# A change to a kernel

A Trainium2 kernel in Tile for eight cores. Each change is traced through the code before it is run; then its result is given, and at the end why.

## The inputs

From the reference program:

~~~python
D_MODEL = 2048
BATCH = 1
SEQ = 256
DEPTH = 1
PLE_DIM = 256
D_FF = ((8 * D_MODEL // 3 + 255) // 256) * 256
MIX_WIDTH = D_MODEL
GDN_HEAD_DIM = 128
GDN_WIDTH = MIX_WIDTH // 2
GDN_HEADS = GDN_WIDTH // GDN_HEAD_DIM
SSM_HEAD_DIM = 64
SSM_WIDTH = MIX_WIDTH - GDN_WIDTH
SSM_HEADS = SSM_WIDTH // SSM_HEAD_DIM
SSM_GROUPS = 2
SSM_STATE = 128
CONV_K = 4
CHUNK = 64
EPS = 1e-6
GDN_QKV_DIM = 3 * GDN_WIDTH
SSM_XBC_DIM = SSM_WIDTH + 2 * SSM_GROUPS * SSM_STATE
IN_SIZES = (GDN_QKV_DIM, GDN_WIDTH, GDN_HEADS, GDN_HEADS, SSM_WIDTH, SSM_XBC_DIM, SSM_HEADS)
IN_DIM = sum(IN_SIZES)
IN_SPLITS = tuple(int(s) for s in np.cumsum(IN_SIZES)[:-1])
kernel_name = 'hybrid_gdn_ssd_macaron_block'
~~~

The reference program's inputs, by name, type and shape, before any split over the cores:

~~~text
x: bfloat16 [1, 256, 2048]
p: bfloat16 [1, 1, 256, 256]
ffn1_norm: bfloat16 [1, 2048]
ffn1_w_gate: bfloat16 [1, 2048, 5632]
ffn1_w_up: bfloat16 [1, 2048, 5632]
ffn1_w_down: bfloat16 [1, 5632, 2048]
mix_norm: bfloat16 [1, 2048]
w_in: bfloat16 [1, 2048, 6688]
gdn_conv_w: bfloat16 [1, 4, 3072]
gdn_a_log: bfloat16 [1, 8]
gdn_dt_bias: bfloat16 [1, 8]
gdn_out_norm: bfloat16 [1, 128]
ssm_conv_w: bfloat16 [1, 4, 1536]
ssm_conv_b: bfloat16 [1, 1536]
ssm_a_log: bfloat16 [1, 16]
ssm_dt_bias: bfloat16 [1, 16]
ssm_d: bfloat16 [1, 16]
ssm_out_norm: bfloat16 [1, 1024]
w_out: bfloat16 [1, 2048, 2048]
ffn2_norm: bfloat16 [1, 2048]
ffn2_w_gate: bfloat16 [1, 2048, 5632]
ffn2_w_up: bfloat16 [1, 2048, 5632]
ffn2_w_down: bfloat16 [1, 5632, 2048]
ple_norm: bfloat16 [1, 2048]
ple_w_gate: bfloat16 [1, 2048, 2048]
ple_w_proj: bfloat16 [1, 256, 2048]
ple_post_norm: bfloat16 [1, 2048]
final_norm: bfloat16 [2048]
~~~

## The kernel

This version passes the check below.

~~~python
import concourse.bass as bass
from concourse import mybir
C = ("core_a", "core_b", "hbm")
BF = mybir.dt.bfloat16
F32 = mybir.dt.float32
I32 = mybir.dt.int32
ALU = mybir.AluOpType
ACT = mybir.ActivationFunctionType
G = [list(range(8))]
EPS = 1e-6
def input_shard_spec():
    return {
        "ffn1_w_gate": (None, None, C),
        "ffn1_w_up": (None, None, C),
        "ffn1_w_down": (None, C, None),
        "ffn2_w_gate": (None, None, C),
        "ffn2_w_up": (None, None, C),
        "ffn2_w_down": (None, C, None),
        "ple_w_gate": (None, None, C),
        "ple_w_proj": (None, None, C),
        "gdn_a_log": (None, C),
        "gdn_dt_bias": (None, C),
        "ssm_a_log": (None, C),
        "ssm_dt_bias": (None, C),
        "ssm_d": (None, C),
        "ssm_out_norm": (None, C),
    }
def kernel(tc, ins, outs):
    nc = tc.nc
    pools = []
    def pool(name, bufs=1, psum=False):
        p = (tc.psum_pool if psum else tc.sbuf_pool)(name=name, bufs=bufs)
        pools.append(p)
        return p.__enter__()
    cst = pool("cst")
    wp = pool("wp")
    act = pool("act")
    wk = pool("wk", bufs=2)
    w1 = pool("w1", bufs=1)
    acc = pool("acc", bufs=3, psum=True)
    sma = pool("sma", bufs=3, psum=True)
    smb = pool("smb", bufs=2, psum=True)
    half = [0]
    tf = pool("tf", bufs=3)
    bg = pool("bg", bufs=4)
    def accp(shape=(128, 512), dt=F32):
        return acc.tile(list(shape), dt, name="accp")
    def smp(shape=(128, 512), dt=F32):
        return (sma, smb)[half[0]].tile(list(shape), dt, name=f"smp{half[0]}")
    mm = nc.tensor.matmul
    nc.scalar.preload_act_table_set("natural_log_exp_and_others")
    V = nc.vector
    S = nc.scalar
    P = nc.gpsimd
    bias = cst.tile([128, 4], F32, name="bias")
    for i, v in enumerate((1.0, EPS, 128.0 * EPS * EPS)):
        V.memset(bias[:, i:i + 1], v)
    one, eps, eps2 = (bias[:, i:i + 1] for i in range(3))
    def rsq(out, in_, alpha, beta=eps):
        S.activation(out, in_, ACT.Ln, scale=alpha, bias=beta)
        S.activation(out, out, ACT.Exp, scale=-0.5)
    def sigmoid(out, in_, final=None, scale=None):
        n = out.shape[0]
        if scale is None:
            V.tensor_scalar(out=out, in0=in_, scalar1=-43.0, scalar2=None, op0=ALU.max)
        else:
            V.tensor_scalar(out=out, in0=in_, scalar1=scale, scalar2=-43.0, op0=ALU.mult, op1=ALU.max)
        S.activation(out, out, ACT.Exp, scale=-1.0)
        S.activation(out, out, ACT.Ln, bias=one[0:n])
        S.activation(out if final is None else final, out, ACT.Exp, scale=-1.0)
    wca = cst.tile([128, 6, 256], BF, name="wca")
    def load_wca(i, n):
        src = ins[n][:] if n == "final_norm" else ins[n][0]
        return nc.sync.dma_start(out=wca[:, i, :], in_=src.rearrange("(c f) -> c f", f=256).unsqueeze(1).to_broadcast([8, 16, 256]))
    wq, wdmas, consts = [], [], []
    def wload(out, in_):
        wq.append((out, in_))
    depth = [3]
    gate = [None, 0]
    def issue(n, after=None):
        if after:
            gate[:] = [after, depth[0]]
        for _ in range(min(n, len(wq))):
            out, in_ = wq.pop(0)
            d = nc.sync.dma_start(out=out, in_=in_)
            deps = [w.ins.name for w in wdmas[-depth[0]:][:1]] if len(wdmas) >= depth[0] else []
            if gate[1]:
                gate[1] -= 1
                deps.append(gate[0])
            for dep in deps:
                tc.add_manual_dep(d.ins, dep, mybir.DependencyInfo(mybir.DependencyClass.Sync, mybir.DependencyReason.DATA), reason="pace")
            wdmas.append(d)
            if len(wdmas) > 2:
                for _ in range(2):
                    if consts:
                        d = consts.pop(0)()
                        if gate[1]:
                            tc.add_manual_dep(d.ins, gate[0], mybir.DependencyInfo(mybir.DependencyClass.Sync, mybir.DependencyReason.DATA), reason="pace")
    def load_gu(l):
        tiles = []
        g, u = ins[f"ffn{l}_w_gate"][0], ins[f"ffn{l}_w_up"][0]
        t0 = wp.tile([128, 16, 512], BF, name="gu0")
        t1 = wp.tile([128, 16, 896], BF, name="gu1")
        def load(t, c, src, o, n, kk):
            for k in range(0, 16, kk):
                wload(t[:, k:k + kk, c:c + n], src[k * 128:(k + kk) * 128, o:o + n].rearrange("(k p) f -> p k f", p=128))
        load(t0, 0, g, 0, 256, 8)
        load(t0, 256, u, 0, 256, 8)
        load(t1, 0, g, 256, 448, 4)
        load(t1, 512, u, 256, 384, 4)
        load(t1, 448, u, 640, 64, 8)
        return [t0, t1]
    def load_down(l):
        t = wp.tile([128, 6, 2048], BF, name="wd")
        d = ins[f"ffn{l}_w_down"][0]
        for k in range(5):
            wload(t[:, k, :], d[k * 128:(k + 1) * 128, :])
        wload(t[0:64, 5, :], d[640:704, :])
        return t
    gu1 = load_gu(1)
    wd1 = load_down(1)
    pid_s = nc.sync.partition_id()
    xo = act.tile([128, 2, 256], BF, name="xo")
    for h in range(2):
        nc.sync.dma_start(out=xo[:, h, :],
                          in_=ins["x"][0, bass.ds(pid_s * 16 + h * 128, 16), :].rearrange("a (c f) -> c a f", f=256))
    load_wca(0, "ffn1_norm")
    issue(2)
    rows2 = cst.tile([32, 128], BF, name="rows2")
    cb = cst.tile([1, 3, 128], BF, name="cb")
    sc = cst.tile([128, 8], BF, name="sc")
    p_in = act.tile([128, 2, 256], BF, name="p_in", tag="t_p")
    wpj = wk.tile([128, 2, 256], BF, name="wpj", tag="sg")
    gs = pid_s // 4
    hsl, gsl = bass.ds(pid_s * 128, 128), bass.ds(gs * 128, 128)
    scw = ins["ssm_conv_w"][0]
    D = nc.sync.dma_start
    consts += [
        lambda: D(out=p_in[:], in_=ins["p"][0, 0].rearrange("(h p) f -> p h f", p=128)),
        lambda: D(out=wpj[:], in_=ins["ple_w_proj"][0].rearrange("(k p) f -> p k f", p=128)),
    ]
    for c0, n, w in ((0, "gdn_a_log", 1), (1, "ssm_a_log", 2), (3, "gdn_dt_bias", 1), (4, "ssm_dt_bias", 2), (6, "ssm_d", 2)):
        consts.append(lambda c0=c0, n=n, w=w: D(out=sc[:, c0:c0 + w], in_=ins[n][0:1, :].to_broadcast([128, w])))
    consts += [
        lambda: load_wca(4, "ple_post_norm"),
        lambda: load_wca(1, "mix_norm"),
        lambda: D(out=rows2[12:16, :], in_=scw[:, hsl]),
        lambda: D(out=rows2[24:25, :], in_=ins["ssm_out_norm"][:, :]),
        lambda: D(out=rows2[25:26, :], in_=ins["gdn_out_norm"][:, :]),
    ]
    for s_ in range(3):
        consts.append(lambda s_=s_: D(out=rows2[s_ * 4:s_ * 4 + 4, :], in_=ins["gdn_conv_w"][0][:, s_ * 1024:(s_ + 1) * 1024][:, hsl]))
    for s_ in range(2):
        consts.append(lambda s_=s_: D(out=rows2[16 + s_ * 4:20 + s_ * 4, :], in_=scw[:, 1024 + s_ * 256:1280 + s_ * 256][:, gsl]))
    consts += [
        lambda: D(out=cb[0:1, 0, :], in_=ins["ssm_conv_b"][:, hsl]),
        lambda: D(out=cb[0:1, 1, :], in_=ins["ssm_conv_b"][:, 1024:1280][:, gsl]),
        lambda: D(out=cb[0:1, 2, :], in_=ins["ssm_conv_b"][:, 1280:1536][:, gsl]),
        lambda: load_wca(2, "ffn2_norm"),
        lambda: load_wca(3, "ple_norm"),
        lambda: load_wca(5, "final_norm"),
    ]
    win = wp.tile([128, 16, 1056], BF, name="win", tag="win")
    W = ins["w_in"][0]
    wcols = [(0, pid_s * 128), (1, pid_s * 128 + 1024), (2, pid_s * 128 + 2048), (3, pid_s * 128 + 5136),
             (4, gs * 128 + 6160), (5, gs * 128 + 6416), (7, pid_s * 128 + 4112), (6, pid_s * 128 + 3072)]
    wload(win[:, :, 1024:1040], W[:, 4096:4112].rearrange("(k p) f -> p k f", p=128))
    wload(win[:, :, 1040:1056], W[:, 6672:6688].rearrange("(k p) f -> p k f", p=128))
    for i, o in wcols:
        for k in (0, 8):
            wload(win[:, k:k + 8, i * 128:(i + 1) * 128],
                  W[k * 128:(k + 8) * 128, bass.ds(o, 128)].rearrange("(k p) f -> p k f", p=128))
    wo = wp.tile([128, 2, 2048], BF, name="wo")
    for i in range(2):
        wload(wo[:, i, :], ins["w_out"][0][bass.ds(pid_s * 128 + i * 1024, 128), :])
    gu2 = load_gu(2)
    wd2 = load_down(2)
    wpl = wp.tile([128, 16, 256], BF, name="wpl", tag="win")
    for k in (0, 8):
        wload(wpl[:, k:k + 8, :], ins["ple_w_gate"][0][k * 128:(k + 8) * 128, :].rearrange("(k p) f -> p k f", p=128))
    identf = cst.tile([128, 128], F32, name="identf")
    V.memset(identf[:], 1.0)
    P.affine_select(out=identf[:], in_=identf[:], pattern=[[-1, 128]], compare_op=ALU.is_equal, fill=0.0, base=0, channel_multiplier=1)
    e16 = cst.tile([128, 16], F32, name="e16")
    V.tensor_reduce(out=e16[:], in_=identf[:].rearrange("p (r a) -> p a r", a=16), axis=mybir.AxisListType.X, op=ALU.add)
    e16f = cst.tile([128, 8, 16], F32, name="e16f")
    V.tensor_copy(e16f[:], e16[:].unsqueeze(1).to_broadcast([128, 8, 16]))
    ident = cst.tile([128, 128], BF, name="ident")
    V.tensor_copy(ident[:], identf[:])
    sel = cst.tile([128, 8, 8, 16], BF, name="sel")
    def late_constants1():
        V.memset(rows2[:], 0.0)
        V.memset(sel[:], 0.0)
        V.memset(ones[:], 1.0)
        V.memset(onesf[:], 1.0)
        V.memset(msk[:], 1.0)
        V.memset(cin[:, :, 0:3], 0.0)
        V.memset(bia4[:], 0.0)
        for c in range(8):
            V.tensor_copy(sel[:, c, c, :], e16[:])
        V.memset(um[:], 1.0)
        P.affine_select(out=um[:], in_=um[:], pattern=[[1, 128]], compare_op=ALU.is_ge, fill=0.0, base=0, channel_multiplier=-1)
        V.tensor_scalar(out=mneg[:, 0, :], in0=um[:], scalar1=-1.0, scalar2=1e30, op0=ALU.add, op1=ALU.mult)
        V.tensor_scalar(out=mneg[:, 1, :], in0=um[:], scalar1=1e30, scalar2=None, op0=ALU.mult)
        for i, n in ((0, 16), (1, 32), (2, 64)):
            nb = 128 // n
            P.affine_select(out=msk[:, i, :], in_=msk[:, i, :], pattern=[[-n, nb], [0, n]], compare_op=ALU.is_ge, fill=0.0, base=0, channel_multiplier=1)
            P.affine_select(out=msk[:, i, :], in_=msk[:, i, :], pattern=[[n, nb], [0, n]], compare_op=ALU.is_ge, fill=0.0, base=n - 1, channel_multiplier=-1)
        for i in (3, 2, 1):
            V.tensor_sub(msk[:, i, :], msk[:, i, :], msk[:, i - 1, :])
    def late_constants2():
        for j, o in ((0, pid_v), (1, pid_v * 2 + 16), (2, pid_v * 2 + 17)):
            V.tensor_copy(selm[:, j:j + 1], identf[0:32, bass.ds(o, 1)])
        V.tensor_scalar(out=selm[:, 3:4], in0=identf[0:32, bass.ds(pid_v + 8, 1)], scalar1=-1.0, scalar2=None, op0=ALU.mult)
        ps = smp((128, 32), BF)
        nc.tensor.transpose(ps[:], rows2[:], ident[0:32, 0:32])
        V.tensor_copy(pc[:], ps[:])
        for i in range(24):
            P.tensor_scalar(out=dg[:, i, :], in0=ident[:], scalar1=pc[:, i:i + 1], scalar2=0.0, op0=ALU.mult, op1=ALU.add)
        V.tensor_copy(scf[:], sc[:])
        V.tensor_copy(bia4[:, 0:3], sc[:, 3:6])
        S.activation(nega[:], scf[:, 0:3], ACT.Exp)
        V.tensor_scalar(out=nega[:], in0=nega[:], scalar1=-1.0, scalar2=None, op0=ALU.mult)
        for r in range(2):
            V.tensor_copy(dsk[r * 64:(r + 1) * 64, :], scf[r * 64:(r + 1) * 64, 6 + r:7 + r])
    ones = cst.tile([128, 128], BF, name="ones")
    onesf = cst.tile([1, 128], F32, name="onesf")
    um = cst.tile([128, 128], F32, name="um")
    mneg = cst.tile([128, 2, 128], F32, name="mneg")
    msk = cst.tile([128, 4, 128], BF, name="msk")
    selm = cst.tile([32, 4], F32, name="selm")
    pc = cst.tile([128, 32], F32, name="pc")
    dg = cst.tile([128, 24, 128], BF, name="dg")
    scf = cst.tile([128, 8], F32, name="scf")
    bia4 = cst.tile([128, 4], F32, name="bia4")
    nega = cst.tile([128, 3], F32, name="nega")
    dsk = cst.tile([128, 1], F32, name="dsk")
    cin = cst.tile([128, 6, 259], BF, name="cin")
    def bcast(out, in_, stream, **pat):
        with tc.collective(replica_groups=G, shared_outs=[out], sems=1, stream=stream) as cc:
            cc.remote_dma_broadcast_einops(out, in_, remote_sem=cc.sems[0], **pat)
            cc.wait_inc(cc.sems[0], 16, acquire=[out])
    def val(g):
        while True:
            try:
                next(g)
            except StopIteration as e:
                return e.value
    def sumsq(h_ap, n=1):
        ss = wk.tile([128, n], F32, name=f"ss{n}")
        for i in range(n):
            junk = wk.tile([128, 256], BF, name="junk")
            S.activation(junk[:], h_ap if n == 1 else h_ap[:, i, :], ACT.Square, accum_out=ss[:, i:i + 1])
        yield
        pt = smp((128, n))
        mm(pt[:], e16f[:].rearrange("p r a -> p (r a)"), ss[:], start=True, stop=True)
        rstd = wk.tile([128, n], F32, name=f"rstd{n}")
        rsq(rstd[:], pt[:], 1.0 / 2048)
        return rstd
    last = [None]
    def norm_ag(hc, ni, h, dst):
        rstd = val(sumsq(hc))
        y = wk.tile([128, 256], BF, name="y")
        V.scalar_tensor_tensor(out=y[:], in0=hc, scalar=rstd[:], in1=wca[:, ni, :], op0=ALU.mult, op1=ALU.mult)
        yield
        half[0] = h
        pt = smp((128, 2, 128), BF)
        for hh in range(2):
            nc.tensor.transpose(pt[:, hh, :], y[:, hh * 128:(hh + 1) * 128], ident[:])
        own = wk.tile([128, 16, 16], BF, name="own")
        last[0] = V.tensor_copy(own[:].rearrange("p (c hh) a -> p hh c a", hh=2), pt[:].rearrange("p hh (c a) -> p hh c a", a=16))
        bcast(dst[:, h], own[:], "AB"[h], repeat="R p k a -> S p R k a")
    def norm_ag2(hc, ni, dst):
        rstd = val(sumsq(hc, 2))
        own = wk.tile([128, 2, 16, 16], BF, name="own2", tag="dec")
        for h in range(2):
            y = wk.tile([128, 256], BF, name="y")
            V.scalar_tensor_tensor(out=y[:], in0=hc[:, h, :], scalar=rstd[:, h:h + 1], in1=wca[:, ni, :], op0=ALU.mult, op1=ALU.mult)
            pt = smp((128, 2, 128), BF)
            for hh in range(2):
                nc.tensor.transpose(pt[:, hh, :], y[:, hh * 128:(hh + 1) * 128], ident[:])
            cp = V.tensor_copy(own[:, h].rearrange("p (c hh) a -> p hh c a", hh=2), pt[:].rearrange("p hh (c a) -> p hh c a", a=16))
            bcast(dst[:, h], own[:, h], "AB"[h], repeat="R p k a -> S p R k a")
        return cp
    def ffn(gu, yT, halves, hid, fts):
        h0, n = halves[0], len(halves)
        N = 128 * n
        tsl = slice(h0 * 128, h0 * 128 + N)
        def rhs(kt):
            if n == 2:
                return yT[:, :, :, kt, :].rearrange("p h r a -> p (h r) a")
            return yT[:, h0, :, kt, :]
        for ft in fts:
            t, o, uo = (gu[0], ft * 128, 256 + ft * 128) if ft < 2 else (gu[1], (ft - 2) * 128, 256 + ft * 128)
            if ft < 5:
                pgu = accp((128, 2, N)) if n == 1 else accp((128, 2, 256))
                for s in range(2):
                    c = uo if s else o
                    if n == 2 and ft == 0 and s == 0:
                        for hv in range(2):
                            for kt in range(16):
                                mm(pgu[:, s, hv * 128:(hv + 1) * 128], t[:, kt, c:c + 128], yT[:, hv, :, kt, :], start=kt == 0, stop=kt == 15)
                    else:
                        for kt in range(16):
                            mm(pgu[:, s, :], t[:, kt, c:c + 128], rhs(kt), start=kt == 0, stop=kt == 15)
                    if s == 0:
                        yield
                pg, pu, M = pgu[:, 0, :], pgu[:, 1, :], 128
            else:
                pgu = accp((128, N))
                for kt in range(16):
                    mm(pgu[:], t[:, kt, 384:512], rhs(kt), start=kt == 0, stop=kt == 15)
                pg, pu, M = pgu[0:64, :], pgu[64:128, :], 64
            th = tf.tile([128, 256], F32, name="th", tag="tf")
            sigmoid(th[0:M, 0:N], pg)
            V.tensor_tensor(out=th[0:M, 0:N], in0=th[0:M, 0:N], in1=pg, op=ALU.mult)
            V.tensor_tensor(out=hid[0:M, ft, tsl], in0=th[0:M, 0:N], in1=pu, op=ALU.mult)
            yield
    def partial(h, n, ops, part):
        po = accp()
        for i, (l, r) in enumerate(ops):
            mm(po[:], l, r, start=i == 0, stop=i == len(ops) - 1)
        if n % 2:
            last[0] = V.tensor_copy(part[:, n * 512:(n + 1) * 512], po[:])
        else:
            S.copy(part[:, n * 512:(n + 1) * 512], po[:])
    def send(part, rc, c, h):
        bcast(rc[:, c], part[:, c], "AB"[h], rearrange="R (S a) f -> S (R a) f")
    def new_part():
        return bg.tile([128, 2048], BF, name="part", tag="big")
    def reduce_norm(rc, scale, hold, hnew, ni, h, dst):
        half[0] = h
        pr = smp((128, 256))
        for c in range(8):
            mm(pr[:], sel[:, c].rearrange("p c a -> p (c a)"), rc[:, c * 256:(c + 1) * 256], start=c == 0, stop=c == 7)
        V.scalar_tensor_tensor(out=hnew, in0=pr[:], scalar=scale, in1=hold, op0=ALU.mult, op1=ALU.add)
        yield
        half[0] = h
        yield from norm_ag(hnew, ni, h, dst)
    def warm(n):
        pw = accp()
        for _ in range(n):
            mm(pw[:], ident[:], wd2[:, 0, 0:512], start=True, stop=True)
    def run(g):
        for _ in g:
            pass
    un = act.tile([128, 2, 256], F32, name="un")
    ur = act.tile([128, 2, 256], BF, name="ur", tag="t_p")
    def ple1():
        pT = wk.tile([128, 2, 2, 128], BF, name="pT", tag="dec")
        pt = smp((128, 2, 2, 128), BF)
        for k in range(2):
            for h in range(2):
                nc.tensor.transpose(pt[:, k, h, :], p_in[:, h, k * 128:(k + 1) * 128], ident[:])
        V.tensor_copy(pT[:], pt[:])
        yield
        uo = wk.tile([128, 2, 256], BF, name="uo", tag="dec")
        pu = smp((128, 2, 256))
        for h in range(2):
            for k in range(2):
                mm(pu[:, h, :], pT[:, k, h, :], wpj[:, k, :], start=k == 0, stop=k == 1)
        S.copy(uo[:], pu[:])
        bcast(ur[:], uo[:], "B", rearrange="R (S a) h f -> S (R a) h f")
    def ple2():
        ru = yield from sumsq(ur[:], 2)
        for h in range(2):
            V.scalar_tensor_tensor(out=un[:, h, :], in0=ur[:, h, :], scalar=ru[:, h:h + 1], in1=wca[:, 4, :], op0=ALU.mult, op1=ALU.mult)
    Sg = act.tile([128, 128], BF, name="Sg")
    Ss = act.tile([128, 128], BF, name="Ss")
    h2 = act.tile([128, 2, 256], F32, name="h2")
    st = [{}, {}]
    h1 = act.tile([128, 2, 256], F32, name="h13")
    yT2 = act.tile([128, 2, 8, 16, 16], BF, name="yTb")
    def scalars(h):
        pz = smp((32, 128))
        for kt in range(16):
            mm(pz[:], win[:, kt, 1024:1056], yT2[:, h, :, kt, :], start=kt == 0, stop=kt == 15)
            if kt == 7:
                yield
        abT = w1.tile([32, 128], F32, name="abT")
        V.tensor_copy(abT[:], pz[:])
        yield
        pab = smp((128, 4))
        mm(pab[:], abT[:], selm[:], start=True, stop=True)
        yield
        xi = wk.tile([128, 4], F32, name="xi")
        V.tensor_tensor(out=xi[:], in0=pab[:], in1=bia4[:], op=ALU.add)
        sp = wk.tile([128, 4], F32, name="sp")
        V.scalar_tensor_tensor(out=sp[:], in0=xi[:], scalar=-1.0, in1=xi[:], op0=ALU.mult, op1=ALU.min)
        S.activation(sp[:], sp[:], ACT.Exp)
        S.activation(sp[:], sp[:], ACT.Ln, bias=one)
        V.scalar_tensor_tensor(out=sp[:], in0=xi[:], scalar=0.0, in1=sp[:], op0=ALU.max, op1=ALU.add)
        bet = wk.tile([128, 1], F32, name="bet")
        S.activation(bet[:], sp[:, 3:4], ACT.Exp, scale=-1.0)
        g3 = wk.tile([128, 3], F32, name="g3")
        V.tensor_tensor(out=g3[:], in0=sp[:, 0:3], in1=nega[:], op=ALU.mult)
        g3b = tf.tile([128, 3, 128], F32, name="g3b", tag="tf")
        V.tensor_copy(g3b[:], g3[:].unsqueeze(2).to_broadcast([128, 3, 128]))
        pgc = smp((128, 4, 128))
        for r in range(3):
            mm(pgc[:, r, :], g3b[:, r, :], um[:], start=True, stop=True)
        mm(pgc[:, 3, 0:3], um[:], g3[:], start=True, stop=True)
        yield
        gc = wk.tile([128, 3], F32, name="gc")
        V.tensor_copy(gc[:], pgc[:, 3, 0:3])
        aT = tf.tile([128, 4, 128], F32, name="aT", tag="tf")
        for r, q, m in ((3, 0, 1), (0, 0, 0), (1, 1, 0), (2, 2, 0)):
            V.scalar_tensor_tensor(out=aT[:, r, :], in0=pgc[:, q, :], scalar=gc[:, q:q + 1], in1=mneg[:, m, :], op0=ALU.subtract, op1=ALU.add)
        dec = wk.tile([128, 4, 128], BF, name="dec")
        S.activation(dec[:, 3, :], aT[:, 3, :], ACT.Exp, scale=-1.0)
        S.activation(dec[:, 0:3, :], aT[:, 0:3, :], ACT.Exp)
        ex = wk.tile([128, 3], F32, name="ex")
        eR = None
        if h == 0:
            V.tensor_tensor(out=ex[:], in0=pgc[:, 0:3, 127], in1=gc[:], op=ALU.subtract)
            S.activation(ex[:], ex[:], ACT.Exp)
        else:
            S.activation(ex[:], gc[:], ACT.Exp)
            eR = w1.tile([128, 3, 128], BF, name="eR")
            S.activation(eR[:], pgc[:, 0:3, :], ACT.Exp)
        st[h].update(dt=sp, bet=bet, dec=dec, ex=ex, eR=eR)
    def proj(h, b):
        pp = accp((128, 3, 128))
        for i in range(3):
            f = b * 3 + i
            for kt in range(16):
                mm(pp[:, i, :], win[:, kt, f * 128:(f + 1) * 128], yT2[:, h, :, kt, :], start=kt == 0, stop=kt == 15)
                if kt % 8 == 7:
                    yield
        S.copy(cin[:, b * 3:b * 3 + 3, 3 + h * 128:131 + h * 128], pp[:])
    def conv(h, b):
        pcv = smp((128, 3, 128))
        for i in range(3):
            f = b * 3 + i
            for t in range(4):
                mm(pcv[:, i, :], dg[:, f * 4 + t, :], cin[:, f, h * 128 + t:h * 128 + t + 128], start=t == 0, stop=t == 3 and b == 0)
            if b == 1:
                mm(pcv[:, i, :], cb[0:1, i, :], ones[0:1, :], start=False, stop=True)
            if i < 2:
                yield
        th = tf.tile([128, 3, 128], F32, name="thc", tag="tf")
        sigmoid(th[:], pcv[:])
        o = wk.tile([128, 3, 128], BF, name=f"s2{b}")
        V.tensor_tensor(out=o[:], in0=th[:], in1=pcv[:], op=ALU.mult)
        st[h]["AB"[b]] = o
        yield
    def gates(h):
        pz = accp((128, 2, 128))
        for i in (1, 0):
            for kt in range(16):
                mm(pz[:, i, :], win[:, kt, (6 + i) * 128:(7 + i) * 128], yT2[:, h, :, kt, :], start=kt == 0, stop=kt == 15)
                if kt % 8 == 7:
                    yield
        sg = wk.tile([128, 2, 128], F32, name="sg", tag="sg")
        sigmoid(sg[:], pz[:])
        V.tensor_tensor(out=sg[:], in0=sg[:], in1=pz[:], op=ALU.mult)
        st[h]["sg"] = sg
    def gdn1(h):
        d = st[h]
        sA, dec, ex, bet = d["A"], d["dec"], d["ex"], d["bet"]
        sq = wk.tile([128, 2, 128], BF, name="sq")
        V.tensor_tensor(out=sq[:, 1, :], in0=sA[:, 1, :], in1=sA[:, 1, :], op=ALU.mult)
        pn = smp((128, 1))
        mm(pn[:], sq[:, 1, :], ones[:, 0:1], start=True, stop=True)
        pk = smp((128, 2, 128))
        mm(pk[:], sA[:, 1, :], sA[:, 0:2, :], start=True, stop=True)
        pT2 = (accp if h else smp)((128, 2, 128), BF)
        nc.tensor.transpose(pT2[:, 0, :], sA[:, 1, :], ident[:])
        nc.tensor.transpose(pT2[:, 1, :], sA[:, 2, :], ident[:])
        yield
        rk = wk.tile([128, 1], F32, name="rk")
        rsq(rk[:], pn[:], 1.0)
        beta = wk.tile([128, 2], F32, name="beta")
        V.tensor_scalar(out=beta[:, 0:1], in0=bet[:], scalar1=rk[:], scalar2=rk[:], op0=ALU.mult, op1=ALU.mult)
        L = wk.tile([128, 128], BF, name="L")
        V.scalar_tensor_tensor(out=L[:], in0=pk[:, 1, :], scalar=beta[:, 0:1], in1=dec[:, 3, :], op0=ALU.mult, op1=ALU.mult)
        V.tensor_scalar(out=beta[:, 1:2], in0=bet[:], scalar1=rk[:], scalar2=None, op0=ALU.mult)
        d.update(sq=sq, beta=beta, L=L, pk=pk, pT2=pT2)
    def gdn2(h):
        d = st[h]
        sA, dec, ex, beta, sq, pk = d["A"], d["dec"], d["ex"], d["beta"], d["sq"], d["pk"]
        QT = wk.tile([128, 128], BF, name="QT")
        V.tensor_tensor(out=QT[:], in0=pk[:, 0, :], in1=dec[:, 0, :], op=ALU.mult)
        pT2 = d["pT2"]
        kd = wk.tile([128, 128], BF, name="kd")
        if h == 0:
            V.tensor_scalar(out=kd[:], in0=pT2[:, 0, :], scalar1=ex[:, 0:1], scalar2=None, op0=ALU.mult)
        else:
            V.tensor_scalar(out=kd[:], in0=pT2[:, 0, :], scalar1=ex[:, 0:1], scalar2=beta[:, 0:1], op0=ALU.mult, op1=ALU.mult)
        vb = wk.tile([128, 128], BF, name="vb")
        V.tensor_scalar(out=vb[:], in0=pT2[:, 1, :], scalar1=beta[:, 1:2], scalar2=None, op0=ALU.mult)
        V.scalar_tensor_tensor(out=sq[:, 0, :], in0=sA[:, 0, :], scalar=128.0 * 128.0 * EPS, in1=sA[:, 0, :], op0=ALU.mult, op1=ALU.mult)
        d.update(QT=QT, kd=kd, vb=vb)
        if h == 1:
            qd = w1.tile([128, 128], BF, name="qd")
            V.tensor_tensor(out=qd[:], in0=sA[:, 0, :], in1=d["eR"][:, 0, :], op=ALU.mult)
            d["qd"] = qd
    def ssm1(h):
        d = st[h]
        sB, dec, ex, dt, sg = d["B"], d["dec"], d["ex"], d["dt"], d["sg"]
        pT2 = smp((128, 2, 128), BF)
        nc.tensor.transpose(pT2[:, 0, :], sB[:, 0, :], ident[:])
        if h == 0:
            nc.tensor.transpose(pT2[:, 1, :], sB[:, 1, :], ident[:])
        xt = wk.tile([128, 2, 64], BF, name="xt")
        V.tensor_copy(xt[:].rearrange("p r f -> p (r f)"), pT2[:, 0, :])
        if h == 0:
            Bt = w1.tile([128, 128], BF, name="Bt")
            V.tensor_copy(Bt[:], pT2[:, 1, :])
            xd = w1.tile([128, 2, 64], BF, name="xd")
            for r in range(2):
                V.tensor_scalar(out=xd[:, r, :], in0=pT2[:, 0, r * 64:(r + 1) * 64], scalar1=ex[:, 1 + r:2 + r], scalar2=dt[:, 1 + r:2 + r], op0=ALU.mult, op1=ALU.mult)
        pcb = smp((128, 128))
        mm(pcb[:], sB[:, 1, :], sB[:, 2, :], start=True, stop=True)
        yield
        M = wk.tile([128, 2, 128], BF, name="M")
        for r in range(2):
            V.scalar_tensor_tensor(out=M[:, r, :], in0=dec[:, 1 + r, :], scalar=dt[:, 1 + r:2 + r], in1=pcb[:], op0=ALU.mult, op1=ALU.mult)
        py = smp((128, 128))
        if h == 1:
            Cd = w1.tile([128, 2, 128], BF, name="Cd")
            V.tensor_tensor(out=Cd[:], in0=d["eR"][:, 1:3, :], in1=sB[:, 2, :].unsqueeze(1).to_broadcast([128, 2, 128]), op=ALU.mult)
        for r in range(2):
            rr = slice(r * 64, (r + 1) * 64)
            mm(py[rr, :], xt[:, r, :], M[:, r, :], start=True, stop=h == 0)
            if h == 1:
                mm(py[rr, :], Ss[:, rr], Cd[:, r, :], start=False, stop=True)
        if h == 0:
            pst = smp((128, 128))
            mm(pst[:], Bt[:], xd[:].rearrange("p r f -> p (r f)"), start=True, stop=True)
            S.copy(Ss[:], pst[:])
        yield
        yo = wk.tile([128, 128], F32, name="yo")
        V.scalar_tensor_tensor(out=yo[:], in0=sB[:, 0, :], scalar=dsk[:], in1=py[:], op0=ALU.mult, op1=ALU.add)
        V.tensor_tensor(out=yo[:], in0=yo[:], in1=sg[:, 1, :], op=ALU.mult)
        y2 = wk.tile([128, 128], BF, name="y2")
        S.activation(y2[:], yo[:], ACT.Square)
        pyy = smp((1, 128))
        mm(pyy[:], ones[:, 0:1], y2[:], start=True, stop=True)
        sr = w1.tile([1, 128], F32, name="sr")
        V.tensor_copy(sr[:], pyy[:])
        qa = bg.tile([1, 8, 128], F32, name="qa", tag="big")
        bcast(qa[:], sr[:], "AB"[h], repeat="R p f -> S p R f")
        d.update(yo=yo, qa=qa)
        yield
    def ssm2(h):
        d = st[h]
        yo, qa = d["yo"], d["qa"]
        gq = w1.tile([1, 128], F32, name="gq")
        V.tensor_reduce(out=gq[:], in_=qa[:, bass.ds((pid_v // 4) * 4, 4), :].rearrange("p r f -> p f r"), axis=mybir.AxisListType.X, op=ALU.add)
        prs = smp((128, 128))
        mm(prs[:], onesf[:], gq[:], start=True, stop=True)
        rs = tf.tile([128, 128], F32, name="rs", tag="tf")
        rsq(rs[:], prs[:], 1.0 / 512)
        yS = wk.tile([128, 128], BF, name="yS")
        V.scalar_tensor_tensor(out=yS[:], in0=yo[:], scalar=pc[:, 24:25], in1=rs[:], op0=ALU.mult, op1=ALU.mult)
        d["yS"] = yS
        yield
    def inverse(h):
        d = st[h]
        L = d["L"]
        pP = smp((128, 128), BF)
        nc.tensor.transpose(pP[:], L[:], ident[:])
        yield
        PP = wk.tile([128, 2, 128], BF, name=f"PP{h}")
        V.tensor_tensor(out=PP[:, 1, :], in0=L[:], in1=msk[:, 0, :], op=ALU.mult)
        V.tensor_tensor(out=PP[:, 0, :], in0=pP[:], in1=msk[:, 0, :], op=ALU.mult)
        pq = smp((128, 4, 128))
        mm(pq[:, 2, :], PP[:, 1, :], PP[:, 0, :], start=True, stop=True)
        mm(pq[:, 3, :], PP[:, 0, :], PP[:, 1, :], start=True, stop=True)
        yield
        X = wk.tile([128, 2, 128], BF, name=f"X{h}")
        V.tensor_tensor(out=X[:], in0=ident[:].unsqueeze(1).to_broadcast([128, 2, 128]), in1=PP[:], op=ALU.subtract)
        PP = wk.tile([128, 2, 128], BF, name=f"PP{h}")
        V.tensor_copy(PP[:], pq[:, 2:4, :])
        Lm = wk.tile([128, 3, 128], BF, name="Lm")
        for k in range(3):
            pq = smp((128, 4, 128))
            if k < 2:
                mm(pq[:, 2, :], PP[:, 1, :], PP[:, 0, :], start=True, stop=True)
                mm(pq[:, 3, :], PP[:, 0, :], PP[:, 1, :], start=True, stop=True)
            mm(pq[:, 0, :], X[:, 1, :], PP[:, 0, :], start=True, stop=True)
            mm(pq[:, 1, :], PP[:, 0, :], X[:, 1, :], start=True, stop=True)
            yield
            if k < 2:
                PP = wk.tile([128, 2, 128], BF, name=f"PP{h}")
                S.copy(PP[:], pq[:, 2:4, :])
            Xn = wk.tile([128, 2, 128], BF, name=f"X{h}")
            V.tensor_tensor(out=Xn[:], in0=pq[:, 0:2, :], in1=X[:], op=ALU.add)
            X = Xn
            V.tensor_tensor(out=Lm[:, k, :], in0=msk[:, k + 1, :], in1=L[:], op=ALU.mult)
        for l in range(1, 4):
            pY = smp((128, 128))
            mm(pY[:], Lm[:, l - 1, :], X[:, 0, :], start=True, stop=True)
            yield
            Y = wk.tile([128, 128], BF, name="Y")
            S.copy(Y[:], pY[:])
            px = smp((128, 2, 128))
            mm(px[:, 0, :], X[:, 1, :], Y[:], start=True, stop=True)
            nx = 2 if l < 3 else 1
            if nx == 2:
                mm(px[:, 1, :], Y[:], X[:, 1, :], start=True, stop=True)
            yield
            Xn = wk.tile([128, 2, 128], BF, name=f"X{h}")
            V.tensor_tensor(out=Xn[:, 0:nx, :], in0=X[:, 0:nx, :], in1=px[:, 0:nx, :], op=ALU.subtract)
            X = Xn
        d["XT"] = X
    def gdn3(h):
        d = st[h]
        XT, vb, kd, QT, sg, sq = d["XT"][:, 0, :], d["vb"], d["kd"], d["QT"], d["sg"], d["sq"]
        u = wk.tile([128, 128], BF, name="u")
        pu_ = smp((128, 128))
        po = smp((128, 128))
        if h == 0:
            mm(pu_[:], XT, vb[:], start=True, stop=True)
            yield
            V.tensor_copy(u[:], pu_[:])
            mm(po[:], u[:], QT[:], start=True, stop=True)
            pS = smp((128, 128))
            mm(pS[:], kd[:], u[:], start=True, stop=True)
            yield
            S.copy(Sg[:], pS[:])
        else:
            pw = smp((128, 128))
            mm(pw[:], kd[:], XT, start=True, stop=True)
            yield
            nw = w1.tile([128, 128], BF, name="nw")
            V.tensor_scalar(out=nw[:], in0=pw[:], scalar1=-1.0, scalar2=None, op0=ALU.mult)
            mm(pu_[:], XT, vb[:], start=True, stop=False)
            mm(pu_[:], nw[:], Sg[:], start=False, stop=True)
            mm(po[:], Sg[:], d["qd"][:], start=True, stop=False)
            yield
            V.tensor_copy(u[:], pu_[:])
            mm(po[:], u[:], QT[:], start=False, stop=True)
            yield
        so = wk.tile([128, 128], BF, name="so")
        S.activation(so[:], po[:], ACT.Square)
        og = tf.tile([128, 128], F32, name="og", tag="tf")
        V.scalar_tensor_tensor(out=og[:], in0=po[:], scalar=pc[:, 25:26], in1=sg[:, 0, :], op0=ALU.mult, op1=ALU.mult)
        pso = smp((128, 128))
        mm(pso[:], ones[:], sq[:, 0, :], start=True, stop=False)
        mm(pso[:], ones[:], so[:], start=False, stop=True)
        yield
        ro = tf.tile([128, 128], F32, name="ro", tag="tf")
        rsq(ro[:], pso[:], 1.0 / 128, eps2)
        oG = wk.tile([128, 128], BF, name="oG")
        V.tensor_tensor(out=oG[:], in0=og[:], in1=ro[:], op=ALU.mult)
        d["oG"] = oG
    def out_proj(h):
        d = st[h]
        part = new_part()
        for n in range(4):
            c = slice(n * 512, (n + 1) * 512)
            partial(h, n, [(d["yS"][:], wo[:, 1, c]), (d["oG"][:], wo[:, 0, c])], part)
            if n % 2:
                yield
        rc[h] = bg.tile([128, 2048], BF, name="rc", tag="big")
        send(part, rc[h], slice(0, 2048), h)
    def downs(wd, hid, h, pieces=1):
        part = new_part()
        hs = slice(h * 128, (h + 1) * 128)
        def mms(po, n, fts):
            for ft in fts:
                K = 64 if ft == 5 else 128
                mm(po[:], hid[0:K, ft, hs], wd[0:K, ft, n * 512:(n + 1) * 512], start=ft == 0, stop=ft == 5)
        def out(po, n):
            c = slice(n * 512, (n + 1) * 512)
            if n == 3:
                m = n * 512 + 256
                S.copy(part[:, m:m + 256], po[:, 256:512])
                last[0] = V.tensor_copy(part[:, m - 256:m], po[:, 0:256])
            elif n % 2:
                V.tensor_copy(part[:, c], po[:])
            else:
                S.copy(part[:, c], po[:])
        p0, p1 = accp(), accp()
        mms(p0, 0, range(5))
        mms(p1, 1, range(4))
        yield
        mms(p0, 0, (5,))
        out(p0, 0)
        mms(p1, 1, (4, 5))
        out(p1, 1)
        t = bg.tile([128, 2048], BF, name="rc", tag="big")
        if pieces == 2:
            send(part, t, slice(0, 1024), h)
        yield
        for n in (2, 3):
            po = accp()
            mms(po, n, range(6))
            out(po, n)
            if n == 2:
                yield
        send(part, t, slice(1024 * (pieces - 1), 2048), h)
        rc[h] = t
        yield
    def ple_norm(h):
        hnew = h3[:, h, :]
        pr = smp((128, 256))
        for c in range(8):
            mm(pr[:], sel[:, c].rearrange("p c a -> p (c a)"), rc[h][:, c * 256:(c + 1) * 256], start=c == 0, stop=c == 7)
        V.scalar_tensor_tensor(out=hnew, in0=pr[:], scalar=0.5, in1=h2[:, h, :], op0=ALU.mult, op1=ALU.add)
        y = wk.tile([128, 256], BF, name="y")
        V.tensor_tensor(out=y[:], in0=hnew, in1=wca[:, 3, :], op=ALU.mult)
        yield
        pt = smp((128, 2, 128), BF)
        for hh in range(2):
            nc.tensor.transpose(pt[:, hh, :], y[:, hh * 128:(hh + 1) * 128], ident[:])
        own = wk.tile([128, 16, 16], BF, name="own")
        V.tensor_copy(own[:].rearrange("p (c hh) a -> p hh c a", hh=2), pt[:].rearrange("p hh (c a) -> p hh c a", a=16))
        bcast(yT4[:, h], own[:], "AB"[h], repeat="R p k a -> S p R k a")
        rstd = yield from sumsq(hnew)
        rt = wk.tile([128, 1], F32, name="rt")
        bcast(rt[:], rstd[:], "AB"[h], rearrange="R (S a) f -> S (R a) f")
        st[h]["rt"] = rt
        yield
    def ple_gate(h):
        pg = accp((128, 2, 128))
        tp = tf.tile([128, 2, 128], F32, name="tp", tag="tf")
        for i in range(2):
            for kt in range(16):
                mm(pg[:, i, :], wpl[:, kt, i * 128:(i + 1) * 128], yT4[:, h, :, kt, :], start=kt == 0, stop=kt == 15)
            (S.copy if i == 0 else V.tensor_copy)(tp[:, i, :], pg[:, i, :])
            if i == 0:
                yield
        yield
        ptg = smp((128, 256))
        for i in range(2):
            nc.tensor.transpose(ptg[:, i * 128:(i + 1) * 128], tp[:, i, :], identf[:])
        gb = wk.tile([128, 256], BF, name="gb", tag="s20")
        if h == 0:
            tg = tf.tile([128, 256], F32, name="tg", tag="tf")
            sigmoid(tg[:], ptg[:], gb[:], st[h]["rt"][:])
        else:
            S.activation(gb[:], ptg[:], ACT.Sigmoid, scale=st[h]["rt"][:])
            nc.scalar.preload_act_table_set("natural_log_exp_and_others")
        gr = wk.tile([128, 256], BF, name="gr", tag="s21")
        bcast(gr[:], gb[:], "AB"[h], rearrange="R (S a) f -> S (R a) f")
        yield
        h4 = tf.tile([128, 256], F32, name="h4", tag="tf")
        V.tensor_tensor(out=h4[:], in0=gr[:], in1=un[:, h, :], op=ALU.mult)
        V.tensor_tensor(out=h4[:], in0=h4[:], in1=h3[:, h, :], op=ALU.add)
        rf = yield from sumsq(h4[:])
        fo = wk.tile([128, 256], BF, name="fo", tag="own")
        V.scalar_tensor_tensor(out=fo[:], in0=h4[:], scalar=rf[:], in1=wca[:, 5, :], op0=ALU.mult, op1=ALU.mult)
        fa = bg.tile([128, 8, 256], BF, name="fa", tag="big")
        bcast(fa[:], fo[:], "AB"[h], repeat="R p f -> S p R f")
        for r in range(8):
            e = (nc.sync, nc.scalar, nc.gpsimd)[r % 3] if h else nc.sync
            e.dma_start(out=outs[0][0, h * 128 + r * 16:h * 128 + r * 16 + 16, :].rearrange("a (c f) -> c a f", f=256), in_=fa[:, r, :])
    rc = [None, None]
    def on(h, *gens):
        for g in gens:
            while True:
                half[0] = h
                try:
                    next(g)
                except StopIteration:
                    break
                yield
    def step(g):
        next(g)
        yield
    def take(g, n=1):
        for _ in range(n):
            if next(g, g) is g:
                return False
        return True
    def call(f, *a):
        f(*a)
        yield from ()
    def chain(*gens):
        for g in gens:
            yield from g
    def renorm(h, scale, hold, hnew, ni, dst):
        yield from reduce_norm(rc[h], scale, hold[:, h, :], hnew[:, h, :], ni, h, dst)
    h3 = act.tile([128, 2, 256], F32, name="h13")
    yT1 = act.tile([128, 2, 8, 16, 16], BF, name="yTa")
    hid1 = act.tile([128, 6, 256], BF, name="hid")
    with tc.manual_schedule(engines={mybir.EngineType.PE}):
        cp = norm_ag2(xo, 0, yT1)
        pid_v = nc.vector.partition_id()
        late_constants1()
        issue(20, after=cp.ins.name)
        depth[0] = 2
        issue(6)
        run(ffn(gu1, yT1, (0, 1), hid1, (0,)))
        g, f1 = ple1(), ffn(gu1, yT1, (0, 1), hid1, (1,))
        take(g)
        take(f1)
        run(g)
        run(f1)
        run(ffn(gu1, yT1, (0, 1), hid1, (2, 3)))
        g = ple2()
        next(g)
        run(ffn(gu1, yT1, (0,), hid1, (4, 5)))
        fB = ffn(gu1, yT1, (1,), hid1, (4, 5))
        take(fB)
        run(on(0, downs(wd1, hid1, 0)))
        run(g)
        issue(3, after=last[0].ins.name)
        run(fB)
        gA = on(0, renorm(0, 0.5, xo, h1, 1, yT2))
        dB = on(1, downs(wd1, hid1, 1))
        take(dB)
        take(gA)
        take(dB)
        take(gA)
        take(dB)
        run(gA)
        issue(3, after=last[0].ins.name)
        run(dB)
        issue(6, after=last[0].ins.name)
        late_constants2()
        gB = on(1, renorm(1, 0.5, xo, h1, 1, yT2))
        sA_, sB_ = on(0, scalars(0)), on(1, scalars(1))
        p00, p01, p10, p11 = (on(h, proj(h, b)) for h in range(2) for b in range(2))
        c00, c01, c10, c11 = (on(h, conv(h, b)) for h in range(2) for b in range(2))
        z0, z1 = on(0, gates(0)), on(1, gates(1))
        s10, s11 = on(0, ssm1(0)), on(1, ssm1(1))
        s20, s21 = on(0, ssm2(0)), on(1, ssm2(1))
        mA = on(0, gdn1(0), call(gdn2, 0), inverse(0), gdn3(0))
        oA, oB = on(0, out_proj(0)), on(1, out_proj(1))
        mB = on(1, gdn1(1), call(gdn2, 1), inverse(1), gdn3(1))
        def warms():
            while True:
                warm(2)
                yield
        wm = warms()
        def seq(*gs):
            for g in gs:
                take(g)
        seq(sA_, sA_, p00, p00, p00, p00, p00, p00, p00, gB, sA_, p01, p01, c00, c00, c00, gB, p01, p01, p01, gB, sA_, p01, p01, z0, z0)
        issue(16, after=last[0].ins.name)
        seq(sA_, mA, z0, z0, z0, mA, c01, c01, mA, c01, sB_, mA, sB_, p10, mA, p10, sB_, p10, mA, p10, s10, mA, p10, p10, p10,
            mA, s10, sB_, mA, c10, c10, c10, sB_, mA, s10, p11, mA, p11, p11, mA, mB, p11, mA, p11, mA, mB, p11, p11, s20, mA, mB, z1)
        run(mA)
        seq(s20, mB, z1, oA, mB, c11, oA, mB, c11)
        run(oA)
        yT3 = act.tile([128, 2, 8, 16, 16], BF, name="yTa")
        hid2 = act.tile([128, 6, 256], BF, name="hid")
        yT4 = act.tile([128, 2, 8, 16, 16], BF, name="yTb")
        gA = on(0, renorm(0, 1.0, h1, h2, 2, yT3))
        fA = on(0, ffn(gu2, yT3, (0,), hid2, range(6)), downs(wd2, hid2, 0))
        seq(mB, c11, mB, z1, mB, z1, gA, z1, mB, wm, gA, s11, wm, mB, wm, gA, s11, wm, mB, wm, mB, wm, s11, wm, mB)
        run(gA)
        issue(len(wq), after=last[0].ins.name)
        fill = fA
        seq(wm, fA, mB, fA, mB, fA, s21, fA)
        run(s21)
        run(mB)
        take(fA)
        while take(oB):
            take(fill)
        take(fill, 3)
        gB = on(1, renorm(1, 1.0, h1, h2, 2, yT3))
        while take(gB):
            take(fill)
        run(fill)
        fB = on(1, ffn(gu2, yT3, (1,), hid2, range(6)), downs(wd2, hid2, 1, 2))
        gA, eA = on(0, ple_norm(0)), on(0, ple_gate(0))
        for g, n in ((fB, 3), (gA, 1), (fB, 1), (gA, 1), (fB, 1), (gA, 9), (fB, 6), (eA, 2), (fB, 1), (eA, 1), (fB, 9), (eA, 9)):
            take(g, n)
        warm(2)
    with tc.manual_schedule(engines={mybir.EngineType.PE, mybir.EngineType.Activation}):
        gB, eB = on(1, ple_norm(1)), on(1, ple_gate(1))
        take(gB)
        warm(3)
        take(gB)
        run(gB)
        nc.scalar.preload_act_table_set("sigmoid_and_others")
        warm(8)
        run(eB)
    for p in reversed(pools):
        p.__exit__(None, None, None)
~~~

## The check

Each version is built for the chip and then run in the instruction-level simulator with its race detector on. The run must end, and the outputs must be finite and agree with the reference within bounds. A version can fail by a data race, a semaphore race, a deadlock, NaN or inf, wrong values, a read of memory that it has not written, or a refusal by the build. The simulator fills memory that was never written with NaN and refuses most reads of bytes that still belong to an earlier tile. Tile gives a tile its slot at its first write; tiles of one tag take their slots in the order in which the code first writes them, while other ready work may be reordered; a deadlock over slots is found when the kernel is built.

## Change 1, to the kernel above

~~~diff
--- before.py
+++ after.py
@@ -90,7 +90,7 @@
             for dep in deps:
                 tc.add_manual_dep(d.ins, dep, mybir.DependencyInfo(mybir.DependencyClass.Sync, mybir.DependencyReason.DATA), reason="pace")
             wdmas.append(d)
-            if len(wdmas) > 2:
+            if len(wdmas) > 4:
                 for _ in range(2):
                     if consts:
                         d = consts.pop(0)()
@@ -783,14 +783,14 @@
         late_constants1()
         issue(20, after=cp.ins.name)
         depth[0] = 2
-        issue(6)
+        issue(3)
         run(ffn(gu1, yT1, (0, 1), hid1, (0,)))
-        g, f1 = ple1(), ffn(gu1, yT1, (0, 1), hid1, (1,))
+        g, f1 = ple1(), ffn(gu1, yT1, (0, 1), hid1, (1, 2, 3))
+        take(f1, 2)
         take(g)
         take(f1)
         run(g)
         run(f1)
-        run(ffn(gu1, yT1, (0, 1), hid1, (2, 3)))
         g = ple2()
         next(g)
         run(ffn(gu1, yT1, (0,), hid1, (4, 5)))
@@ -798,7 +798,7 @@
         take(fB)
         run(on(0, downs(wd1, hid1, 0)))
         run(g)
-        issue(3, after=last[0].ins.name)
+        issue(4, after=last[0].ins.name)
         run(fB)
         gA = on(0, renorm(0, 0.5, xo, h1, 1, yT2))
         dB = on(1, downs(wd1, hid1, 1))
@@ -808,9 +808,9 @@
         take(gA)
         take(dB)
         run(gA)
-        issue(3, after=last[0].ins.name)
+        issue(2, after=last[0].ins.name)
         run(dB)
-        issue(6, after=last[0].ins.name)
+        issue(7, after=last[0].ins.name)
         late_constants2()
         gB = on(1, renorm(1, 0.5, xo, h1, 1, yT2))
         sA_, sB_ = on(0, scalars(0)), on(1, scalars(1))
~~~

### Trace

1. The diff, hunk by hunk.
 - `if len(wdmas) > 4:` in `issue`: from which weight DMA on the `consts` lambdas are popped. Touches `p_in` (tag `t_p`), `wpj` (tag `sg`), `sc`, `rows2`, `cb` and `wca`.
 - `issue(3)` for `issue(6)`: three fewer entries of `wq` at that point.
 - The `ffn` of ft 1 becomes fts `(1, 2, 3)`, with `take(f1, 2)` ahead of `take(g)`; the separate run of `(2, 3)` goes. Touches the `acc` and `sma` PSUM tiles, `tf`, `hid1`, and `pT`/`uo` (tag `dec`).
 - `issue(4, ...)` for `issue(3, ...)`.
 - `issue(2, ...)` for `issue(3, ...)` and `issue(7, ...)` for `issue(6, ...)`.

2. The `consts` threshold. The list holds 2 + 5 + 5 + 3 + 2 + 3 + 3 = 23 lambdas. `issue(2)` runs before the list is filled, leaving `wdmas` at 2. In `issue(20)` the first two weight DMAs bring it to 3 and 4 and pop nothing. The third brings it to 5 and pops `p_in` and `wpj`. From there two go per DMA, so 12 DMAs empty the list, at `wdmas` = 16. Is any constant read in program order before its load? `ple1` reads `p_in` and `wpj`, and `late_constants2` reads `rows2` and `sc`, all after `issue(20)`. It closes there: every constant is still queued inside `issue(20)`.

3. The gate on those constants. `issue(20, after=cp.ins.name)` sets `gate` to 3, and each of the first three weight DMAs takes one off. When the first pop now happens `gate[1]` is 0, so no constant carries the manual dependency on `cp`. Does a load then overtake `V.memset(rows2[:], 0.0)`? That memset is in `late_constants1()`, called before `issue(20)`, and the overlapping writes are tracked by Tile. The gate was labelled `reason="pace"` and is not what orders the data. No fault.

4. The `ffn`/`ple1` interleave. For ft < 5 the generator yields twice: at `if s == 0: yield` and at the end. `take(f1, 2)` therefore finishes all of ft 1, including its sigmoid and the `hid` write.
 - `take(g)` then writes `pT`, the following `take(f1)` runs the gate half of ft 2, `run(g)` does the `wpj` matmuls and the broadcast, and `run(f1)` finishes ft 2 and ft 3.
 - At most one `accp` tile is half done while `ple1` uses `smp` tiles. `acc` has three slots, `sma` three.
 - The order of first writes within tag `dec` stays `own2`, `pT`, `uo`; within `t_p`, `p_in` and then `ur`.
 - Does any later code miss fts 2 and 3 of `hid1`? `run(f1)` precedes `downs(wd1, hid1, 0)`. This closes.

5. The length of `wq`, by position.
 - `load_gu(1)`: 2 + 2 + 4 + 4 + 2 = 14, positions 1 to 14.
 - `load_down(1)`: five loads plus `t[0:64, 5, :]` = 6, positions 15 to 20.
 - `win`: 2 narrow loads plus 8 × 2 = 18, positions 21 to 38.
 - `wo`: 2, positions 39 and 40.
 - `load_gu(2)`: 14, positions 41 to 54.
 - `load_down(2)`: 6, positions 55 to 60; `wd2[:, 0, :]` is 55.
 - `wpl`: 2, positions 61 and 62.

6. The running totals. Before: 2, 22, 28, 31, 34, 40, and after `issue(16)` 56. After the change: 2, 22, 25, 29, 31, 38, and after `issue(16)` 54. The new counts are 3 + 4 + 2 + 7 = 16 where the old were 6 + 3 + 3 + 6 = 18. So two loads slip past each later boundary. The last call, `issue(len(wq), ...)`, takes the remaining 8 instead of 6.

7. Readers of `win`. `scalars(0)` first reads `win[:, kt, 1024:1056]`, then `proj` and `gates` read columns up to 1024. All follow `issue(7, ...)`, at which the total is 38, exactly the end of `win`. This closes on the count 38.

8. Readers of `wo`. Positions 39 and 40 now go first in `issue(16, ...)`. The first reader is `partial` in `out_proj(0)`, at `oA` in the `seq(s20, mB, z1, oA, ...)` line, after that call. The gate of `issue(16)` is the `own` copy of `norm_ag` for half 1, which does not depend on `wo`. This closes; `wo` merely lands later.

9. Readers of `gu2`. Positions 41 to 54 are all inside `issue(16)`, and `fA` starts only after `run(gA)`. Closed by 54.

10. Readers of `wd2`. Besides `downs(wd2, ...)` there is `warm`: `mm(pw[:], ident[:], wd2[:, 0, 0:512], start=True, stop=True)`. Where is `warm` first called? `wm` first appears in `seq(mB, c11, mB, z1, mB, z1, gA, z1, mB, wm, ...)`, and each `take(wm)` runs `warm(2)`. That line stands before `run(gA)` and `issue(len(wq), after=last[0].ins.name)`. In the passing code position 55, the DMA of `wd2[:, 0, :]`, was in `issue(16)`, whose total was 56. Now the total is 54, and position 55 is in `issue(len(wq), ...)`, which comes after every `wm` in that line.

11. Does anything else write those bytes under `wd2`? `wd2` is `load_down(2)`'s tile, `name="wd"` in the pool `wp`, whose `bufs` is 1, so it shares a slot with `wd1`. The only writes to it are the six `wload`s. `wd1` held that slot, but its bytes are another tile's. Tile gives `wd2` its slot at its first write, and at these matmuls it has had none. The matmuls sit in a `manual_schedule` section for PE, and the code traces them before the late issue. Nor can the later DMA be a producer for them: traced afterwards, it can only be ordered behind the reads.

12. Can the fault be harmless because `pw` is never read? The product is discarded, so no wrong value reaches an output. The read itself remains: bytes of a tile nobody has written, over a slot that last belonged to `wd1`. The check refuses such a read whatever becomes of the result. A stop at build over a slot never granted is the other way it could show, but the printed code does not show how the builder treats a read before the first write.

13. Remaining place: `wpl` (positions 61 and 62, tag `win`) is still issued in the last call, and `ple_gate` reads it later. The pacing dependencies point only to earlier DMAs and to copies already traced, so they form no cycle.

14. Weighing. The hoisted `ffn` work, the constants and the loads of `win`, `wo` and `gu2` hold. The fault is the two lost issues: on every schedule `warm` reads `wd2[:, 0, 0:512]` before the DMA that fills it has been traced. The forecast is a read of never-written or another tile's memory; a build-time deadlock over the slot is the lesser alternative.

Verdict before the run: it reads memory that it has not written, or goes out of bounds (chance of passing: 4 in 100).

### Result

The version read memory that it had not written, or went out of bounds.

~~~text
concourse.bass_interp.WorkerFailure: Worker process crashed during simulation: 1 (exit code 1), 2 (exit code 1), 3 (exit code 1), 4 (exit code 1), 5 (exit code 1), 6 (exit code 1), 7 (exit code 1), 8 (exit code 1)
Worker 1 raised RuntimeError: Attempt to read data for sbuf tensor wd_150 (id: 21) accessed memory that's potentially conflicting with
- wd_132 (line 114, id: 10)
(The other workers' errors are in this exception's `raised`, and on stderr.)
~~~

## Trying a fix

Steps 10 and 11 found this fault: `wd_150` (id 21) is `wd2`, read by `warm`, and `wd_132` (line 114, id 10) is `wd1` in the same slot. `issue(18)` raises that call's total from 54 to 56, covering position 55 and leaving the changed earlier counts alone.

~~~diff
--- before.py
+++ after.py
@@ -832,5 +832,5 @@
                 take(g)
         seq(sA_, sA_, p00, p00, p00, p00, p00, p00, p00, gB, sA_, p01, p01, c00, c00, c00, gB, p01, p01, p01, gB, sA_, p01, p01, z0, z0)
-        issue(16, after=last[0].ins.name)
+        issue(18, after=last[0].ins.name)
         seq(sA_, mA, z0, z0, z0, mA, c01, c01, mA, c01, sB_, mA, sB_, p10, mA, p10, sB_, p10, mA, p10, s10, mA, p10, p10, p10,
             mA, s10, sB_, mA, c10, c10, c10, sB_, mA, s10, p11, mA, p11, p11, mA, mB, p11, mA, p11, mA, mB, p11, p11, s20, mA, mB, z1)
~~~

The total becomes 38 + 18 = 56, as in the passing kernel, so the load of `wd2[:, 0, :]` is traced before the first `warm` and Tile orders the matmuls behind it. The last call again takes 6. The two `wo` loads come later, gated by a copy that needs no `wo`, and still precede `out_proj(0)`. No tile or slot is added. A second fault hidden behind the early stop remains possible, but the other hunks traced clean. Chance of passing: 92 in 100.

The patched version passed the check.

The run confirms that the read is gone and that the patched version passes as a whole; it was not run on a chip. The patch cures the fault and keeps the smaller earlier counts, but gives up the shorter total at the end of this call, 56 again. A total of 55 would cover the read, so `issue(17, ...)` or a larger `issue(7, ...)` was another place. No hunk was tested alone.

## Why change 1 failed

The deciding rule comes from the check: it refuses most reads of bytes that still belong to an earlier tile, a plain matmul's among them, even where the product is discarded. Before the change the counts 2 + 20 + 6 + 3 + 3 + 6 + 16 = 56 protected `warm`, since `issue(16, ...)` included number 55.

On a chip (not run), no value would be harmed by the code: `pw` is never read, and the later `accp` groups begin with `start=True`. Only the checker objects.

The trace in hindsight. Step 10 decided it: total 54 against position 55, with `wm` before the last `issue`. Recounted, the positions of step 5 and the totals of step 6 hold, and the patched version passed with a total of 56.

Step 6's "two loads slip past each later boundary" is not true of every boundary: 31 against 29, 40 against 38 and 56 against 54 are two each, but 28 against 25 and 34 against 31 are three.

The result settles step 12's open doubt: the build gave a program, and the simulator refused the read over the earlier tile's bytes. Step 11's remark that `wd2` has no slot at these matmuls rested on a stated rule; how the builder gave the tile an address before that write is not printed.

No second fault showed in the patched version.

To carry over. When counts passed to a queue-draining call such as `issue` are changed, number the queue entries and recheck the running total before each reader, including filler matmuls whose result is discarded.
